# A decoder block with mLSTM and S5 branches and squared-ReLU feed-forward

A Trainium2 kernel in Tile, and a series of changes to it. Each change is traced through the code, then its result is given.

The kernel normalises 1040 rows in `ln0_pipe`, keeps them transposed as `hT_hi` and `hT_lo`, and walks a list of weight jobs whose matmuls are interleaved with convolution, mLSTM and S5 steps from `lanes`. `mm3` builds each fp32 product from three F32R matmuls that accumulate in one PSUM tile. After the branches are mixed, `wo_mm`, `ln1_norm` and `ln1_tr` produce the `ACC` and `H1` tiles, and a loop over 32 feed-forward tiles runs `up_mm` and adds `dn_mm` results into the eight `ACC` tiles before `tail` normalises and stores them. Many SBUF tiles share the 30 slots of pool `big` under tag `s`, while the streamed feed-forward weights, except up tile 0, use small tags of pool `ffn`. The framework derives waits from the recorded accesses, hands out the slots of a tag in the order of first writes, and takes a slot back after the tile's last access.

## The inputs

The reference program's inputs, by name, type and shape:

~~~text
x: float32 [1, 1024, 1024]
meta_tokens: float32 [16, 1024]
ln0_g: float32 [1024]
ln0_b: float32 [1024]
w_in: float32 [1, 1024, 5640]
b_in: float32 [1, 5640]
qk_conv_w: float32 [1, 4, 1024]
qk_conv_b: float32 [1, 1024]
s5_lambda_re: float32 [1, 32, 64]
s5_lambda_im: float32 [1, 32, 64]
s5_log_dt: float32 [1, 32]
s5_b_re: float32 [1, 32, 64, 16]
s5_b_im: float32 [1, 32, 64, 16]
s5_c_re: float32 [1, 32, 16, 64]
s5_c_im: float32 [1, 32, 16, 64]
s5_d: float32 [1, 512]
s5_w_glu: float32 [1, 512, 2048]
m_norm_g: float32 [1, 1024]
m_w_out: float32 [1, 1024, 1024]
w_o: float32 [1, 1024, 1024]
ln1_g: float32 [1, 1024]
ln1_b: float32 [1, 1024]
w_up: float32 [1, 1024, 4096]
b_up: float32 [1, 4096]
w_down: float32 [1, 4096, 1024]
ln2_g: float32 [1, 1024]
ln2_b: float32 [1, 1024]
~~~

## The kernel

This version passes the check below. Parts that the changes do not touch are left out, as marked.

~~~python
import math
from contextlib import ExitStack
import numpy as np
import concourse.bass as bass
import concourse.tile as tile
from concourse import mybir
from concourse._compat import with_exitstack
F32 = mybir.dt.float32
F32R = mybir.dt.float32r
I32 = mybir.dt.int32
AF = mybir.ActivationFunctionType
OP = mybir.AluOpType
P = 128
D = 1024
KT = D // P
SEQ = 1024
META = 16
LEN = SEQ + META
HEADS = 4
DK = 128
DV = 256
NCH = 9
NB = LEN // 8
FF = 4096
ALPHA = 2.0 ** 0.25
EPS = 1e-5
SLOT = 1056
NEG = -1.0e30
FAR = 30000.0
JU, JQ, JK, JO, JGS, JGM = 0, 4, 8, 12, 20, 28
# ... lines 31 to 35 left out
MAGIC = 1.5 * 2 ** 23
ORDER = "q0 q1 v0 q2 v1 o0 o1 q3 v2 o2 o3 u0 u1 u2 u3 v3 o4 o5 o6 o7 g0 g1 g2 g3 g4 g5 g6 g7 m0"
S5_START = "u0"
BLK = ((0, 256), (256, 640), (640, 1040))
HALF = ((0, 512), (512, 1024))
def rows0(t):
    return t * P, P if t < 8 else META
def chunk(c):
    return (0, META) if c == 0 else (META + (c - 1) * P, P)
class Lane:
    def __init__(self):
        self.q = []
        self.at = 0.0
    def add(self, gen):
        self.q.append(gen)
    def run(self, now):
        while self.q and self.at <= now:
            try:
                d = next(self.q[0])
                self.at = (self.at if now == float("inf") else max(self.at, now)) + d
            except StopIteration:
                self.q.pop(0)
    def step(self):
        while self.q:
            try:
                next(self.q[0])
                return
            except StopIteration:
                self.q.pop(0)
    def drain(self):
        self.run(float("inf"))
        self.at = 0.0
@with_exitstack
def decoder_block(
    ctx: ExitStack, tc: tile.TileContext,
    x, meta, ln0, wf, bf, wv0, wv, bv, bif, conv, wglu, mng, wmo, wo, ln1, ln1r, wup, bup, wdn, ln2r, ln0r,
    s5l, s5b, s5c, s5d, out,
):
    nc = tc.nc
    v_, a_, g_, t_ = nc.vector, nc.scalar, nc.gpsimd, nc.tensor
    const = ctx.enter_context(tc.tile_pool(name="const", bufs=1, side="left"))
    big = ctx.enter_context(tc.tile_pool(name="big", bufs=30, side="left"))
    psum = ctx.enter_context(tc.tile_pool(name="psum", bufs=1, space=bass.MemoryType.PSUM))
    dram = ctx.enter_context(tc.tile_pool(name="dram", bufs=1, space=bass.MemoryType.DRAM))
    mid_ctx = ExitStack()
    mid = mid_ctx.enter_context(tc.tile_pool(name="mid", bufs=1, side="left"))
    h8_ctx = ExitStack()
    h8 = h8_ctx.enter_context(tc.tile_pool(name="h8", bufs=1, side="right"))
    def slot(name, dt=F32):
        return big.tile([P, SLOT], dt, tag="s", name=name)
    def mmps(name="mm"):
        return psum.tile([P, 512], F32, tag="mm", bufs=5, name=name)
    def sdps(name="sd"):
        return psum.tile([P, 512], F32, tag="sd", bufs=3, name=name)
    def f32(ap):
        return ap.bitcast(F32)
    def row_bcast(src, n, off=0):
        return bass.AP(tensor=src.tensor, offset=src.offset + off, ap=[[0, P], [1, n]])
    lanes = {"ml": Lane(), "cv": Lane(), "s5": Lane(), "s5c": Lane(), "s5g": Lane()}
    clock = [0.0]
    def pump(dt):
        clock[0] += dt
        for l in lanes.values():
            l.run(clock[0])
    jp = const.tile([P, P], I32, name="jp")
    g_.iota(jp, pattern=[[1, P]], base=0, channel_multiplier=-1)
    ident = const.tile([P, P], F32, name="ident")
    v_.tensor_scalar(ident, jp, 0.0, None, op0=OP.is_equal)
    mask = const.tile([P, P], F32, name="mask")
    v_.tensor_scalar(mask, jp, 0.0, FAR, op0=OP.is_lt, op1=OP.mult)
    eps_t = const.tile([P, 1], F32, name="eps_t")
    v_.memset(eps_t, EPS)
    hpi_t = const.tile([P, 1], F32, name="hpi_t")
    v_.memset(hpi_t, math.pi / 2)
    ln0t = const.tile([P, 2, KT], F32, name="ln0t")
    bft = const.tile([P, 36], F32, name="bft")
    ln1t = const.tile([P, 2, KT], F32, name="ln1t")
    bupt = const.tile([P, 32], F32, name="bupt")
    convt = const.tile([P, 8, 5], F32, name="convt")
    mngt = const.tile([P, 8], F32, name="mngt")
    def rsqrt(var, n, pre, pool):
        y = pool.tile([P, 16], F32, tag="rs_y", bufs=4, name=pre + "y")[:, :n]
        u = pool.tile([P, 16], F32, tag="rs_u", bufs=4, name=pre + "u")[:, :n]
        a_.activation(y, var, AF.Sqrt, bias=eps_t[:, 0:1])
        v_.reciprocal(y, y)
        v_.scalar_tensor_tensor(u, var, EPS, y, op0=OP.add, op1=OP.mult)
        v_.tensor_tensor(u, u, y, op=OP.mult)
        v_.tensor_scalar(u, u, -0.5, 1.5, op0=OP.mult, op1=OP.add)
        v_.tensor_tensor(y, y, u, op=OP.mult)
        return y
    def row_stats(src, pre, pool):
        st = pool.tile([P, 2, 6], F32, tag="ln_st", bufs=3, name=pre + "st")
        mv = pool.tile([P, 2], F32, tag="ln_mv", bufs=4, name=pre + "mv")
        for i in range(2):
            v_.bn_stats(st[:, i, :], src[:, i * 512:(i + 1) * 512])
        v_.bn_aggr(mv, st.rearrange("p a b -> p (a b)"))
        return mv, rsqrt(mv[:, 1:2], 1, pre, pool)
    class Job:
        def __init__(self, loads, run):
            self.loads, self.run = loads, run
            self.raw, self.w, self.tag, self.ran = None, None, None, set()
    ring = [None]
    def load_w(job):
        job.raw = []
        for src, n in job.loads:
            r = slot("wraw") if ring[0] is None else ring[0].tile([P, 1024], F32, tag="wr", bufs=3, name="wraw")
            nc.sync.dma_start(r[:, :n], src)
            job.raw.append(r)
# ... lines 144 to 157 left out
    def mm3(ps, terms, every=2):
        n = len(terms)
        dt = 3 * every * max(0.108, ps.shape[-1] / 2400.0)
        for i, (ah, al, bh, bl) in enumerate(terms):
            t_.matmul(ps, ah, bh, start=(i == 0), stop=False)
            t_.matmul(ps, ah, bl, start=False, stop=False)
            t_.matmul(ps, al, bh, start=False, stop=(i == n - 1))
            if i % every == every - 1:
                pump(dt)
    def next_split(jobs, i):
        if i + 1 < len(jobs) and jobs[i + 1].w is None:
            split_w(jobs[i + 1])
    hT_hi = h8.tile([P, KT, LEN], F32R, name="hT_hi")
    hT_lo = h8.tile([P, KT, LEN], F32R, name="hT_lo")
    ah_dr = dram.tile([SEQ, D], F32, name="ah_dr")
    all_jobs = []
    def fm_run(blocks, base, evac, done=None):
        def one(job, bi):
            (wh, wl), = job.w
            c0, c1 = blocks[bi]
            ps = mmps()
            mm3(ps[:, :c1 - c0],
                [(wh[:, k * P:(k + 1) * P], wl[:, k * P:(k + 1) * P],
                  hT_hi[:, k, base + c0:base + c1], hT_lo[:, k, base + c0:base + c1]) for k in range(KT)])
            evac(bi, c0, c1, ps[:, :c1 - c0])
        def run(job):
            for bi in range(len(blocks)):
                if bi in job.ran:
                    continue
                one(job, bi)
                if bi == 0:
                    job.after()
            if done:
                done()
        return run, one
    def fm_job(idx, blocks, base, evac, done=None):
        run, one = fm_run(blocks, base, evac, done)
        all_jobs.append(Job([(wf[idx].rearrange("p k f -> p (k f)"), KT * P)], run))
        all_jobs[-1].one = one
    IF = mid.tile([P, 2, NCH, HEADS], F32, name="IF")
    bift = const.tile([P, 8], F32, name="bift")
    acol = mid.tile([P, 36], F32, name="acol")
    ecol = mid.tile([P, 36], F32, name="ecol")
    grow_dr = dram.tile([36, P], F32, name="grow_dr")
    wrow_dr = dram.tile([36, P], F32, name="wrow_dr")
    QK, VT, HM, HMREADY = {}, {}, {}, set()
    def qk_job(h, isk):
        st = {}
        ci = h + 4 * isk
        def evac(bi, c0, c1, ps):
            if bi == 0:
                st["pre"] = slot("cpre")
                v_.memset(st["pre"][:, 0:3], 0.0)
            a_.activation(st["pre"][:, 3 + c0:3 + c1], ps, AF.Identity, bias=bft[:, JQ + ci:JQ + ci + 1])
        def done():
            lanes["cv"].add(conv_steps(st["pre"]))
        def conv_steps(pre):
# ... lines 215 to 222 left out
            yield 1.2
            r = slot("kT" if isk else "qT")
            v_.scalar_tensor_tensor(r[:, :LEN], y[:, :LEN], DK ** -0.5 if isk else 1.0, pre[:, :LEN],
                                    op0=OP.mult, op1=OP.mult)
            QK[h, isk] = r
            yield 0.5
        fm_job(JQ + ci, BLK, 0, evac, done)
    def v_job(h):
        W = 264 if h == 0 else 256
        if h == 0:
            loads = [(wv0[:, 4 * i:4 * i + 4].rearrange("p k f -> p (k f)"), 4 * W) for i in range(2)]
        else:
            loads = [(wv[h - 1, :, 4 * i:4 * i + 4].rearrange("p k f -> p (k f)"), 4 * W) for i in range(2)]
        def run(job):
            bvt = mid.tile([P, DV], F32, tag="bvt", bufs=1, name="bvt")
# ... lines 238 to 241 left out
            v0 = mid.tile([P, 258], F32, tag="v0", bufs=2, name="v0")
# ... lines 243 to 265 left out
    def gates():
        with ExitStack() as gc:
            pool = [slot("gts"), slot("gts")]
            cnt = [0]
            def gt(name, n=P, rows=36):
                i = cnt[0]
                cnt[0] += 1
                return pool[i // 8][:rows, (i % 8) * P:(i % 8) * P + n]
# ... lines 274 to 295 left out
            row = mid.tile([1, 112], F32, name="row")
            mrow = mid.tile([1, 40], F32, name="mrow")
# ... lines 298 to 323 left out
    def bcast_row(dst, src, h):
        nc.sync.dma_start(dst[:, 0:META], bass.AP(tensor=src.tensor, offset=src.offset + h * P,
                                                  ap=[[0, P], [1, META]]))
        nc.sync.dma_start(dst[:, META:LEN].rearrange("p (c s) -> p c s", s=P),
                          bass.AP(tensor=src.tensor, offset=src.offset + (4 + h) * P,
                                  ap=[[0, P], [4 * P, NCH - 1], [1, P]]))
    def mlstm(h):
# ... lines 331 to 338 left out
        dec = mid.tile([P, 16], F32, tag="dec", bufs=2, name="dec")
# ... lines 340 to 350 left out
        def A(c):
            c0, n = chunk(c)
            if c < NCH - 1:
                ps = sdps("pk")
                t_.transpose(ps[:n, :DK], kT[:, c0:c0 + n], ident)
                kws[c] = mid.tile([P, DK], F32, tag="kw", bufs=2, name="kw")
                a_.activation(kws[c][:n], ps[:n, :DK], AF.Copy, scale=gB[:n, c0 + n - 1:c0 + n])
            if c > 0:
                ps = sdps("pS")
                t_.matmul(ps[:, :P], kT[:, c0:c0 + n], qT[:, c0:c0 + n], start=True, stop=True)
                sws[c] = mid.tile([P, P], F32, tag="sw", bufs=2, name="sw")
                v_.tensor_tensor(sws[c], ps[:, :P], gB[:, c0:c0 + n], op=OP.mult)
        nrm = {}
        def B(c):
            c0, n = chunk(c)
            if c > 0:
                pn = sdps("pn")
                t_.matmul(pn[:, :257], qi[:, c0:c0 + n], Cs[c][:, :257], start=True, stop=False)
                t_.matmul(pn[:, :257], sws[c], vt[c][:, :257], start=False, stop=True)
            if c < NCH - 1:
                pu = sdps("pu")
                t_.matmul(pu[:, :257], kws[c][:n], vt[c][:n, :257], start=True, stop=True)
                Cs[c + 1] = mid.tile([P, 258], F32, tag="C", bufs=2, name="C")
                if c == 0:
                    v_.tensor_copy(Cs[1][:, :257], pu[:, :257])
                else:
                    v_.scalar_tensor_tensor(Cs[c + 1][:, :257], Cs[c][:, :257], dec[:, c:c + 1], pu[:, :257],
                                            op0=OP.mult, op1=OP.add)
            if c > 0:
                i = (c - 1) % 4
                if i == 0:
                    nrm[(c - 1) // 4] = (slot("hraw"), mid.tile([P, 4, 2], F32, tag="hmv", bufs=2, name="hmv"))
                hraw, mv = nrm[(c - 1) // 4]
                hr = hraw[:, i * DV:(i + 1) * DV]
                dd = mid.tile([P, 2], F32, tag="dd", bufs=3, name="dd")
                st = mid.tile([P, 6], F32, tag="hst", bufs=3, name="hst")
# ... lines 387 to 423 left out
    us_dr = dram.tile([512, 8, NB], F32, name="us_dr")
    ys_dr = dram.tile([4, P, 8, P], F32, name="ys_dr")
    def u_job(i):
        st = {}
        def evac(bi, c0, c1, ps):
            if bi == 0:
                st["u"] = slot("uT")
            o = st["u"][:, :LEN].rearrange("p (j c) -> p c j", j=8)
            a_.activation(o[:, c0 // 8:c1 // 8, :], ps.rearrange("p (c j) -> p c j", j=8), AF.Identity,
                          bias=bft[:, JU + i:JU + i + 1])
        def done():
            nc.sync.dma_start(us_dr[i * P:(i + 1) * P].rearrange("p j c -> p (j c)"), st["u"][:, :LEN])
            UD.add(i)
            lanes["s5c"].add(s5_consts(i))
            lanes["s5"].add(s5_batch(i))
# ... lines 439 to 456 left out
    def cmul(eng, orr, oi, ar, ai, br, bi, t1, t2):
        eng.tensor_tensor(t1, ar, br, op=OP.mult)
        eng.tensor_tensor(t2, ai, bi, op=OP.mult)
        eng.tensor_tensor(orr, t1, t2, op=OP.subtract)
        eng.tensor_tensor(t1, ar, bi, op=OP.mult)
        eng.tensor_tensor(t2, ai, br, op=OP.mult)
        eng.tensor_tensor(oi, t1, t2, op=OP.add)
    def s5_pre():
        def t16(name):
            return mid.tile([P, 16], F32, name="s5_" + name)
        lam = mid.tile([P, 3, 16], F32, name="s5_lam")
# ... lines 468 to 472 left out
        dtl = mid.tile([32, 16], F32, name="s5_d")
        nc.sync.dma_start(dtl, s5d)
        S5["d"] = dtl
        eye = mid.tile([32, 16], F32, name="s5_eye")
        S5["eye"] = eye
        v_.tensor_tensor(eye, ident[:32, 0:16], ident[:32, 16:32], op=OP.add)
        S5["ni"] = mid.tile([P, 16], I32, name="s5_ni")
# ... lines 480 to 503 left out
        E = es[:, 0:288].rearrange("p (r e q) -> p r e q", r=2, q=16)
        ER = es[:, 288:544].rearrange("p (r e q) -> p r e q", r=2, q=16)
# ... lines 506 to 511 left out
        p8 = mid.tile([P, 2, 16], F32, name="s5_p8")
# ... lines 513 to 546 left out
        def v3(ap):
            return ap.rearrange("p (a b) -> p a b", b=16)
# ... lines 549 to 554 left out
    GEL = {}
    def s5_consts(b):
        E, ER = S5["E"], S5["ER"]
        q0 = 4 * b
        def B4(ri):
            return S5["bb"][:, ri * 256 + q0 * 16:ri * 256 + (q0 + 4) * 16].rearrange("p (q h) -> p q h", h=16)
        def C4(ri):
            return S5["bc"][:, 512 + ri * 256 + q0 * 16:512 + ri * 256 + (q0 + 4) * 16].rearrange(
                "p (q h) -> p q h", h=16)
        def E4(x, ri):
            return x[:, ri, :, q0:q0 + 4].rearrange("p e q -> p q e")
        Pt, tm = slot("s5P"), slot("s5tm")
        sh = [P, 4, 8, 16]
        def v4(ap):
            return ap.rearrange("p (q e h) -> p q e h", q=4, h=16)
# ... lines 570 to 598 left out
        BD = [Rr[:, 576:704].rearrange("p (q g h) -> p q g h", q=4, h=16),
# ... lines 600 to 614 left out
        for q in range(4):
            o = ps[:32, q * P:(q + 1) * P]
            t_.matmul(o, Rr[:, 576 + q * 32:576 + q * 32 + 32], Rr[:, q * 144:q * 144 + P], start=True, stop=False)
            t_.matmul(o, Rr[:, 704 + q * 32:704 + q * 32 + 32], Ri[:, q * 144:q * 144 + P], start=False, stop=True)
        a_.activation(Kt, ps[:32, :], AF.Copy)
        for q in range(4):
# ... lines 621 to 631 left out
        T = slot("s5T")
# ... lines 633 to 650 left out
    def u_load(b):
        U = slot("s5U")
        uv = U[:, :8 * NB].rearrange("p (g c) -> p g c", g=8)
        for j in range(8):
            src = us_dr[b * P:(b + 1) * P, j, :].rearrange("(g h) c -> h g c", h=16)
            nc.sync.dma_start(uv[16 * j:16 * j + 16], src)
        S5["u", b] = U
        return U
    def s5_batch(b):
        U = S5["u", b] if ("u", b) in S5 else u_load(b)
# ... lines 661 to 666 left out
        Z = slot("s5Z")
        for q in range(4):
            ps = sdps("s5z")
            for ri in range(2):
                for g2 in range(2):
                    t_.matmul(ps[64 * g2:64 * g2 + 64, ri * 130:ri * 130 + 130],
                              Mi[:, ri * 512 + q * P + 64 * g2:ri * 512 + q * P + 64 * g2 + 64],
                              uv[:, 2 * q + g2, :], start=True, stop=True)
            a_.activation(Z[:, 0:1040].rearrange("p (r q c) -> p r q c", r=2, q=4)[:, :, q, :],
                          ps[:, 0:260].rearrange("p (r c) -> p r c", r=2), AF.Copy)
# ... lines 677 to 693 left out
        def mid4(ap):
            return ap.rearrange("p (q c) -> p q c", q=4)[:, :, 1:129]
# ... lines 696 to 710 left out
        Y = slot("s5Y")
        for hf in range(2):
            ps = sdps("s5y")
            for q in range(4):
# ... lines 715 to 717 left out
                o = ps[:, gi * P:(gi + 1) * P]
                t_.matmul(o, Mx[:, g * P:(g + 1) * P], uv[:, g, 2:130], start=True, stop=False)
                t_.matmul(o, Rr[rows, q * 144 + 16:q * 144 + 144], Z[rows, q * P:(q + 1) * P],
                          start=False, stop=False)
                t_.matmul(o, Ri[rows, q * 144 + 16:q * 144 + 144], Z[rows, 512 + q * P:512 + (q + 1) * P],
                          start=False, stop=True)
                if gi == 1:
                    yield 2.6
# ... lines 726 to 744 left out
    HMO = {}
    hm_dr = dram.tile([KT, P, D], F32, name="hm_dr")
    def o_job(f):
        def evac(bi, c0, c1, ps):
            if bi == 0:
                o_job.s = slot("osig")
            a_.activation(o_job.s[:, c0:c1], ps, AF.Sigmoid, bias=bft[:, JO + f:JO + f + 1])
            v_.tensor_tensor(HM[f][:, c0:c1], HM[f][:, c0:c1], o_job.s[:, c0:c1], op=OP.mult)
        def done():
            nc.sync.dma_start(hm_dr[f], HM.pop(f)[:, :D])
        fm_job(JO + f, HALF, META, evac, done)
    def hmo_load():
        rs = {}
        for k in range(KT + 2):
            if k < KT:
                rs[k] = slot("hmr")
                nc.sync.dma_start(rs[k][:, :D], hm_dr[k])
            if k >= 2:
                HMO[k - 2] = split_act(rs.pop(k - 2), "hmo")
            yield 0.6
    def split_act(src, name, n=1024):
        hi, lo = slot(name + "h", F32R), slot(name + "l", F32R)
        a_.activation(hi[:, :n], src[:, :n], AF.Copy)
        v_.tensor_tensor(lo[:, :n], src[:, :n], f32(hi[:, :n]), op=OP.subtract)
        return hi, lo
    MIX, SG, SGM = {}, {}, {}
    def gs_job(f):
        def evac(bi, c0, c1, ps):
            if bi == 0:
                SG[f] = slot("sgs")
            a_.activation(SG[f][:, c0:c1], ps, AF.Sigmoid, bias=bft[:, JGS + f:JGS + f + 1])
        fm_job(JGS + f, HALF, META, evac)
    def glu_job(f):
        def run(job):
# ... lines 779 to 785 left out
            for zz in (1, 0):
                for bi, (c0, c1) in enumerate(HALF):
# ... lines 788 to 793 left out
                    if zz:
                        a_.activation(z2[:, c0:c1], ps, AF.Sigmoid)
                        if bi == 0:
                            job.after()
                    else:
                        v_.tensor_tensor(z2[:, c0:c1], ps, z2[:, c0:c1], op=OP.mult)
                        v_.tensor_tensor(MIX[f][:, c0:c1], z2[:, c0:c1], MIX[f][:, c0:c1], op=OP.mult)
        all_jobs.append(Job([(wglu[f].rearrange("p k z f -> p (k z f)"), 1024)], run))
    def gm_job(f):
        def evac(bi, c0, c1, ps):
            if bi == 0:
                SGM[f] = slot("sgm")
            a_.activation(SGM[f][:, c0:c1], ps, AF.Sigmoid, bias=bft[:, JGM + f:JGM + f + 1])
        fm_job(JGM + f, HALF, META, evac)
# ... lines 808 to 825 left out
    def ln0_load(t):
        c0, n = rows0(t)
        xt = slot("x0")
        if t == 0:
            nc.sync.dma_start(xt[:META, :D], meta)
            nc.sync.dma_start(xt[META:, :D], x[0:P - META, :])
        else:
            nc.sync.dma_start(xt[:n, :D], x[c0 - META:c0 - META + n, :])
        return xt
    def mm_one(job, bi):
        job.one(job, bi)
        job.ran.add(bi)
    def ln0_pipe(xs, jobs):
        L, lo_todo, blocks = {}, [], []
        ready = {1: 0, 4: 1, 8: 2}
        for it in range(NCH + 2):
            A, B, C = it, it - 1, it - 2
# ... lines 843 to 854 left out
                                  scale=ln0t[:, 0, k:k + 1], bias=ln0t[:, 1, k:k + 1])
                def ev(k):
                    v_.tensor_scalar(h3[:, k, :n], pss[k // 4][:, (k % 4) * P:(k % 4) * P + n],
                                     ln0t[:, 0, k:k + 1], ln0t[:, 1, k:k + 1], op0=OP.mult, op1=OP.add)
                vq = [lambda k=k: ev(k) for k in (2, 3, 7)]
            if B >= 0 and B < NCH:
                nB = rows0(B)[1]
                mv, y, u = L.pop(B)
                v_.reciprocal(y, y)
            if A < NCH:
                nA = rows0(A)[1]
                xa = xs[A]
                st = mid.tile([P, 2, 6], F32, tag="ln_st", bufs=3, name="st0")
                v_.bn_stats(st[:nA, 0, :], xa[:nA, 0:512])
            if B >= 0 and B < NCH:
                v_.scalar_tensor_tensor(u, mv[:nB, 1:2], EPS, y, op0=OP.add, op1=OP.mult)
            if A < NCH:
                v_.bn_stats(st[:nA, 1, :], xa[:nA, 512:1024])
            if B >= 0 and B < NCH:
                v_.tensor_tensor(u, u, y, op=OP.mult)
            if A < NCH:
                mvA = mid.tile([P, 2], F32, tag="ln_mv", bufs=4, name="mv0")
                v_.bn_aggr(mvA[:nA], st[:nA].rearrange("p a b -> p (a b)"))
                yA = mid.tile([P, 16], F32, tag="rs_y", bufs=4, name="y0")[:nA, :1]
                uA = mid.tile([P, 16], F32, tag="rs_u", bufs=4, name="u0")[:nA, :1]
                a_.activation(yA, mvA[:nA, 1:2], AF.Sqrt, bias=eps_t[:nA, 0:1])
                L[A] = (mvA, yA, uA)
            if vq:
                vq.pop(0)()
            if B >= 0 and B < NCH:
                v_.tensor_scalar(u, u, -0.5, 1.5, op0=OP.mult, op1=OP.add)
            if vq:
                vq.pop(0)()
            if B >= 0 and B < NCH:
                v_.tensor_tensor(y, y, u, op=OP.mult)
            if vq:
                vq.pop(0)()
            if B >= 0 and B < NCH:
                v_.tensor_scalar(xs[B][:nB, :D], xs[B][:nB, :D], mv[:nB, 0:1], y, op0=OP.subtract, op1=OP.mult)
            if C >= 0:
                a_.activation(hT_hi[:, :, c0:c0 + n], h3[:, :, :n], AF.Copy)
                g_.tensor_tensor(hT_lo[:, :, c0:c0 + n], h3[:, :, :n], f32(hT_hi[:, :, c0:c0 + n]), op=OP.subtract)
            if lo_todo:
                lo_todo.pop(0)()
            if it < len(jobs):
                lo_todo.append(split_w(jobs[it], True))
            if blocks:
                mm_one(*blocks.pop(0))
            if C in ready and ready[C] < 2:
                blocks += [(j, ready[C]) for j in jobs]
        for bb in blocks:
            mm_one(*bb)
    def ln0_ah(t, xt):
        c0, n = rows0(t)
        r = META if t == 0 else 0
        g_.tensor_tensor(xt[:n, :D], xt[:n, :D], gB0[:n, :D], op=OP.mult)
        g_.tensor_tensor(xt[:n, :D], xt[:n, :D], bB0[:n, :D], op=OP.add)
        nc.sync.dma_start(ah_dr[c0 - META + r:c0 - META + n, :], xt[r:n, :D])
    for w in ORDER.split():
        n, i = w[0], int(w[1:])
        if n == "q":
            qk_job(i, 0)
            qk_job(i, 1)
        elif n == "v":
            v_job(i)
        elif n == "u":
            u_job(i)
        elif n == "o":
            o_job(i)
        elif n == "g":
            gs_job(i)
        else:
            gm_job(i)
        all_jobs[-1].tag = w
    for f in range(KT):
        glu_job(f)
    NM = 1
    for f in range(KT):
        if f + NM < KT:
            gm_job(f + NM)
        if f == 0:
            all_jobs[-1].tag = "hmo"
        ym_job(f)
    for i, j in enumerate(all_jobs):
        j.after = (lambda i=i: next_split(all_jobs, i))
    xs = {}
    for t in range(3):
        xs[t] = ln0_load(t)
    for t in (0, 1, 2, 3):
        load_w(all_jobs[t])
        xs[3 + t] = ln0_load(3 + t)
    nc.sync.dma_start(convt, conv)
    nc.sync.dma_start(mngt, mng)
    nc.sync.dma_start(bift, row_bcast(bif, 8))
    xs[7], xs[8] = ln0_load(7), ln0_load(8)
    with tc.manual_schedule():
        ln0_pipe(xs, all_jobs[:4])
    nc.sync.dma_start(gB0[:, :D], row_bcast(ln0r, D, 0))
    nc.sync.dma_start(bB0[:, :D], row_bcast(ln0r, D, D))
    g_.tensor_scalar(gB0[:, :D], gB0[:, :D], ALPHA, None, op0=OP.mult)
    g_.tensor_scalar(bB0[:, :D], bB0[:, :D], ALPHA, None, op0=OP.mult)
    for t in range(NCH):
        ln0_ah(t, xs.pop(t))
    nc.sync.dma_start(ln1t, ln1)
    nc.sync.dma_start(bupt, bup)
    jobs = all_jobs
    for i, j in enumerate(jobs):
        if j.raw is None and j.w is None:
            load_w(j)
        if j.w is None:
            split_w(j)
        if j.ran:
            next_split(jobs, i)
        for d in (1, 2):
            if i + d < len(jobs) and jobs[i + d].raw is None and jobs[i + d].w is None:
                load_w(jobs[i + d])
        if j.tag == S5_START:
            lanes["s5c"].add(s5_pre())
        if j.tag and j.tag[0] == "o":
            while int(j.tag[1:]) not in HMREADY:
                lanes["cv"].drain()
                lanes["ml"].step()
        if j.tag == "hmo":
            for l in lanes.values():
                l.drain()
            mid_ctx.close()
            ring_ctx = ExitStack()
            ring[0] = ring_ctx.enter_context(tc.tile_pool(name="ring", bufs=1, side="left"))
            lanes["s5"].add(hmo_load())
        j.run(j)
        j.w = None
    ring_ctx.close()
    ext_ctx = ExitStack()
    ext = ext_ctx.enter_context(tc.tile_pool(name="ext", bufs=1, side="left"))
    wo_hi = h8.tile([P, KT, LEN], F32R, tag="hT_hi", name="wo_hi")
    wo_lo = h8.tile([P, KT, LEN], F32R, tag="hT_lo", name="wo_lo")
    for k in range(KT):
        r = slot("woraw")
        nc.sync.dma_start(r[:, :D], wo[k * P:(k + 1) * P, :])
        a_.activation(wo_hi[:, k, :D], r[:, :D], AF.Copy)
        v_.tensor_tensor(wo_lo[:, k, :D], r[:, :D], f32(wo_hi[:, k, :D]), op=OP.subtract)
    g1B = ext.tile([P, D], F32, tag="e", bufs=3, name="g1B")
    b1B = ext.tile([P, D], F32, tag="e", bufs=3, name="b1B")
    nc.sync.dma_start(g1B, row_bcast(ln1r, D, 0))
    nc.sync.dma_start(b1B, row_bcast(ln1r, D, D))
    g_.tensor_scalar(g1B, g1B, ALPHA, None, op0=OP.mult)
    g_.tensor_scalar(b1B, b1B, ALPHA, None, op0=OP.mult)
    MH, ACC, H1 = {}, {}, {}
    def mix_split(t):
        hi, lo = slot("mxh", F32R), slot("mxl", F32R)
        for k in range(KT):
            a_.activation(hi[:, k * P:(k + 1) * P], MIX[k][:, t * P:(t + 1) * P], AF.Copy)
            v_.tensor_tensor(lo[:, k * P:(k + 1) * P], MIX[k][:, t * P:(t + 1) * P],
                             f32(hi[:, k * P:(k + 1) * P]), op=OP.subtract)
        MH[t] = (hi, lo)
    def ah_load(t):
        ACC[t] = slot("acc")
        nc.sync.dma_start(ACC[t][:, :D], ah_dr[t * P:(t + 1) * P, :])
    def wo_mm(t):
        hi, lo = MH.pop(t)
        for c0, c1 in HALF:
            ps = mmps()
            mm3(ps, [(hi[:, k * P:(k + 1) * P], lo[:, k * P:(k + 1) * P], wo_hi[:, k, c0:c1], wo_lo[:, k, c0:c1])
                     for k in range(KT)])
            v_.tensor_tensor(ACC[t][:, c0:c1], ps, ACC[t][:, c0:c1], op=OP.add)
    def ln1_norm(t):
        acc = ACC[t]
        mv, y = row_stats(acc, "l1", const)
        v_.tensor_scalar(acc[:, :D], acc[:, :D], mv[:, 0:1], y, op0=OP.subtract, op1=OP.mult)
    def ln1_tr(t):
        acc = ACC[t]
        hf = slot("hf")
        h4 = hf[:, :D].rearrange("p (k s) -> p k s", k=KT)
        half, cc = t // 4, (t % 4) * P
        if t % 4 == 0:
            H1[half] = [(slot("h1h", F32R), slot("h1l", F32R)) for _ in range(4)]
        for kk in range(2):
            ps = sdps("ln1")
            for i in range(4):
                t_.transpose(ps[:, i * P:(i + 1) * P], acc[:, (kk * 4 + i) * P:(kk * 4 + i + 1) * P], ident)
            for i in range(4):
                k = kk * 4 + i
                if i < 2:
                    a_.activation(h4[:, k, :], ps[:, i * P:(i + 1) * P], AF.Identity, scale=ln1t[:, 0, k:k + 1],
                                  bias=ln1t[:, 1, k:k + 1])
                else:
                    v_.tensor_scalar(h4[:, k, :], ps[:, i * P:(i + 1) * P], ln1t[:, 0, k:k + 1],
                                     ln1t[:, 1, k:k + 1], op0=OP.mult, op1=OP.add)
            for kp in range(2):
                hi, lo = H1[half][2 * kk + kp]
                k = 4 * kk + 2 * kp
                o_h = hi[:, :D].rearrange("p (a s) -> p a s", a=2)[:, :, cc:cc + P]
                o_l = lo[:, :D].rearrange("p (a s) -> p a s", a=2)[:, :, cc:cc + P]
                a_.activation(o_h, h4[:, k:k + 2, :], AF.Copy)
                v_.tensor_tensor(o_l, h4[:, k:k + 2, :], f32(o_h), op=OP.subtract)
    def ln1_acc(t):
        g_.tensor_tensor(ACC[t][:, :D], ACC[t][:, :D], g1B, op=OP.mult)
        g_.tensor_tensor(ACC[t][:, :D], ACC[t][:, :D], b1B, op=OP.add)
    NT = FF // P
    ffn = [None]
    WU, WD, ACT = {}, {}, {}
    def up_load(i):
        if i < 1:
            WU[i] = slot("wur0")[:, :D]
            nc.sync.dma_start(WU[i], wup[i].rearrange("p k f -> p (k f)"))
            return
        r = ffn[0].tile([P, D], F32, tag="wur", bufs=2, name="wur")
        nc.sync.dma_start(r, wup[i].rearrange("p k f -> p (k f)"))
        WU[i] = r
    def up_split(i):
        r = WU[i]
        if i < 1:
            hi, lo = slot("wuh0", F32R)[:, :D], slot("wul0", F32R)[:, :D]
        else:
            hi = ffn[0].tile([P, D], F32R, tag="wuh", bufs=2, name="wuh")
            lo = ffn[0].tile([P, D], F32R, tag="wul", bufs=2, name="wul")
        a_.activation(hi, r, AF.Copy)
        v_.tensor_tensor(lo, r, f32(hi), op=OP.subtract)
        WU[i] = (hi, lo)
    def dn_load(i):
        r = ffn[0].tile([P, D], F32, tag="wdr", bufs=2, name="wdr")
        nc.sync.dma_start(r, wdn[i * P:(i + 1) * P, :])
        WD[i] = r
    def dn_split(i):
        r = WD[i]
        hi = ffn[0].tile([P, D], F32R, tag="wdh", bufs=4, name="wdh")
        lo = ffn[0].tile([P, D], F32R, tag="wdl", bufs=4, name="wdl")
        a_.activation(hi, r, AF.Copy)
        v_.tensor_tensor(lo, r, f32(hi), op=OP.subtract)
        WD[i] = (hi, lo)
    def up_mm(i, which=(0, 1)):
        hi, lo = WU[i]
        if 0 in which:
            ACT[i] = slot("acth", F32R), slot("actl", F32R)
        ah, al = ACT[i]
        for bi, (c0, c1) in enumerate(HALF):
            if bi not in which:
                continue
            ps = mmps()
            terms = []
            for k in range(KT):
                th, tl = H1[bi][k // 2]
                s = slice((k % 2) * 512, (k % 2) * 512 + 512)
                terms.append((hi[:, k * P:(k + 1) * P], lo[:, k * P:(k + 1) * P], th[:, s], tl[:, s]))
            mm3(ps, terms)
            r = ext.tile([P, D], F32, tag="e", bufs=3, name="relu")
            a_.activation(r[:, 0:512], ps, AF.Relu, bias=bupt[:, i:i + 1])
            v_.tensor_tensor(r[:, 512:1024], r[:, 0:512], r[:, 0:512], op=OP.mult)
            a_.activation(ah[:, c0:c1], r[:, 512:1024], AF.Copy)
            v_.tensor_tensor(al[:, c0:c1], r[:, 512:1024], f32(ah[:, c0:c1]), op=OP.subtract)
        if 1 in which:
            WU.pop(i)
    def dn_mm(b, nb, last):
        n = 0
        for t in range(8):
            for c0, c1 in HALF:
                ps = mmps() if n % 8 < 5 else sdps()
                n += 1
                terms = []
                for i in range(b, b + nb):
                    ah, al = ACT[i]
                    wh, wl = WD[i]
                    terms.append((ah[:, t * P:(t + 1) * P], al[:, t * P:(t + 1) * P], wh[:, c0:c1], wl[:, c0:c1]))
                mm3(ps, terms)
                v_.tensor_tensor(ACC[t][:, c0:c1], ps, ACC[t][:, c0:c1], op=OP.add)
            if last:
                tail(t)
    fin = {}
    def tail(t):
        acc = ACC[t]
        mv, y = row_stats(acc, "l2", const)
        for c0, c1 in HALF:
            v_.scalar_tensor_tensor(acc[:, c0:c1], acc[:, c0:c1], mv[:, 0:1], fin["g"][:, c0:c1],
                                    op0=OP.subtract, op1=OP.mult)
        for c0, c1 in HALF:
            if t == 7:
                v_.scalar_tensor_tensor(acc[:, c0:c1], acc[:, c0:c1], y, fin["b"][:, c0:c1],
                                        op0=OP.mult, op1=OP.add)
            else:
                a_.activation(acc[:, c0:c1], acc[:, c0:c1], AF.Copy, scale=y)
                g_.tensor_tensor(acc[:, c0:c1], acc[:, c0:c1], fin["b"][:, c0:c1], op=OP.add)
            nc.sync.dma_start(out[t * P:(t + 1) * P, c0:c1], acc[:, c0:c1])
    mix_split(0)
    mix_split(1)
    ah_load(0)
    for t in range(8):
        if t + 1 < 8:
            ah_load(t + 1)
        wo_mm(t)
        if t == 0:
            for tt in range(2, 8):
                mix_split(tt)
            MIX.clear()
        ln1_norm(t)
        if t > 0:
            ln1_tr(t - 1)
            ln1_acc(t - 1)
        if t == 4:
            up_load(0)
        if t == 6:
            up_split(0)
    h8_ctx.close()
    ffn[0] = ctx.enter_context(tc.tile_pool(name="ffn", bufs=1, side="right"))
    up_load(1)
    up_mm(0, (0,))
    ln1_tr(7)
    ln1_acc(7)
    dn_load(0)
    dn_load(1)
    for i in range(NT):
        if i + 1 < NT:
            up_split(i + 1)
        if i + 2 < NT:
            up_load(i + 2)
        dn_split(i)
        if i + 2 < NT:
            dn_load(i + 2)
        if i == NT - 1:
            fin["g"], fin["b"] = slot("g2B"), slot("b2B")
            nc.sync.dma_start(fin["g"][:, :D], row_bcast(ln2r, D, 0))
            nc.sync.dma_start(fin["b"][:, :D], row_bcast(ln2r, D, D))
        up_mm(i, (1,) if i < 1 else (0, 1))
        if i % 2 == 0 and 2 <= i < NT - 2:
            dn_mm(i - 2, 2, False)
            for ii in (i - 2, i - 1):
                ACT.pop(ii)
                WD.pop(ii)
    H1.clear()
    dn_mm(NT - 4, 4, True)
    ext_ctx.close()
_IN_SHAPES = None
def _lay_out(inputs):
    a = {k: np.asarray(v) for k, v in inputs.items()}
    def tiles(w):
        k, n = w.shape
        return np.ascontiguousarray(w.reshape(k // P, P, n // P, P).transpose(2, 1, 0, 3))
    def cols(vec):
        return np.ascontiguousarray(vec.reshape(-1, P).T)
    w, b = a["w_in"][0], a["b_in"][0]
    feat = np.r_[0:1536, 2560:3584, 3592:5640]
    vcol = w[:, 1536:2560].reshape(KT, P, HEADS, DV).transpose(2, 1, 0, 3)
    gate = w[:, 3584:3592].reshape(KT, P, 8).transpose(1, 0, 2)
    g = {}
    g["x"] = a["x"][0]
    g["meta"] = a["meta_tokens"]
    g["ln0"] = np.stack([cols(a["ln0_g"]), cols(a["ln0_b"])], 1)
    g["wf"] = tiles(w[:, feat])
    g["bf"] = cols(b[feat])
    g["wv0"] = np.concatenate([vcol[0], gate], 2)
    g["wv"] = vcol[1:]
    g["bv"] = b[1536:2560]
    g["bif"] = b[3584:3592]
    g["conv"] = np.concatenate([a["qk_conv_w"][0], a["qk_conv_b"][0][None]], 0).reshape(5, 8, P).transpose(2, 1, 0)
    g["wglu"] = a["s5_w_glu"][0].reshape(4, P, 2, KT, P).transpose(3, 1, 0, 2, 4)
    g["mng"] = cols(a["m_norm_g"][0])
    g["wmo"] = tiles(a["m_w_out"][0])
    g["wo"] = a["w_o"][0]
    g["ln1"] = np.stack([cols(a["ln1_g"][0]), cols(a["ln1_b"][0])], 1)
    g["ln1r"] = np.concatenate([a["ln1_g"], a["ln1_b"]], 0)
    g["wup"] = tiles(a["w_up"][0])
    g["bup"] = cols(a["b_up"][0])
    g["wdn"] = a["w_down"][0]
    g["ln2r"] = np.concatenate([a["ln2_g"], a["ln2_b"]], 0)
    g["ln0r"] = np.stack([a["ln0_g"], a["ln0_b"]], 0)
    def pairs(z):
        return z.reshape((16, 2, 64) + z.shape[2:]).swapaxes(0, 1).swapaxes(1, 2).reshape((P, 16) + z.shape[2:])
    ldt = np.repeat(a["s5_log_dt"][0][:, None], 64, 1)
    g["s5l"] = np.stack([pairs(a["s5_lambda_re"][0]), pairs(a["s5_lambda_im"][0]), pairs(ldt)], 1)
    g["s5b"] = np.stack([pairs(a["s5_b_re"][0]), pairs(a["s5_b_im"][0])], 1).reshape(P, 512)
    g["s5c"] = np.stack([pairs(a["s5_c_re"][0].swapaxes(1, 2)), pairs(a["s5_c_im"][0].swapaxes(1, 2))],
                        1).reshape(P, 512)
    g["s5d"] = a["s5_d"][0].reshape(16, 32).T
    return {k: np.ascontiguousarray(z) for k, z in g.items()}
_ORDER = ["x", "meta", "ln0", "wf", "bf", "wv0", "wv", "bv", "bif", "conv", "wglu", "mng", "wmo", "wo", "ln1", "ln1r",
          "wup", "bup", "wdn", "ln2r", "ln0r", "s5l", "s5b", "s5c", "s5d"]
def kernel(**inputs):
    import concourse.bacc as _bacc
    from concourse.bass_utils import run_bass_kernel_spmd as _run
    laid = _lay_out(inputs)
    nc = _bacc.Bacc("TRN2", target_bir_lowering=False, num_devices=1)
    arrays, args = {}, []
    for name in _ORDER:
        z = laid[name]
        arrays[f"in_{name}_dram"] = z
        args.append(nc.dram_tensor(f"in_{name}_dram", z.shape, mybir.dt.from_np(z.dtype), kind="ExternalInput").ap())
    args.append(nc.dram_tensor("out_0_dram", (SEQ, D), F32, kind="ExternalOutput").ap())
    with tile.TileContext(nc, schedule_with_timeline_sim=True) as tc:
        decoder_block(tc, *args)
    r = _run(nc, [arrays], core_ids=[0])
    return r.results[0]["out_0_dram"].reshape(1, SEQ, D)
~~~

## The check

Each version is built for the chip and then run in the instruction-level simulator with its race detector on. The run must end, and the outputs must be finite and agree with the reference within bounds. A version can fail by a data race (a PSUM bank conflict among them), a semaphore race, a deadlock, NaN or inf, wrong values, a read of memory that it has not written, or a refusal by the build. The simulator fills memory that was never written with NaN and refuses most reads of bytes that still belong to an earlier tile. Tile gives a tile its slot at its first write; tiles of one tag take their slots in the order in which the code first writes them, while other ready work may be reordered; a deadlock over slots is found when the kernel is built.

## Change 1, to the kernel above

~~~diff
--- before.py
+++ after.py
@@ -1054,7 +1054,7 @@
     ffn = [None]
     WU, WD, ACT = {}, {}, {}
     def up_load(i):
-        if i < 1:
+        if i < 2:
             WU[i] = slot("wur0")[:, :D]
             nc.sync.dma_start(WU[i], wup[i].rearrange("p k f -> p (k f)"))
             return
@@ -1063,7 +1063,7 @@
         WU[i] = r
     def up_split(i):
         r = WU[i]
-        if i < 1:
+        if i < 2:
             hi, lo = slot("wuh0", F32R)[:, :D], slot("wul0", F32R)[:, :D]
         else:
             hi = ffn[0].tile([P, D], F32R, tag="wuh", bufs=2, name="wuh")
@@ -1151,18 +1151,20 @@
             ln1_acc(t - 1)
         if t == 4:
             up_load(0)
+            up_load(1)
         if t == 6:
             up_split(0)
+            up_split(1)
     h8_ctx.close()
     ffn[0] = ctx.enter_context(tc.tile_pool(name="ffn", bufs=1, side="right"))
-    up_load(1)
     up_mm(0, (0,))
+    up_mm(1, (0,))
     ln1_tr(7)
     ln1_acc(7)
     dn_load(0)
     dn_load(1)
     for i in range(NT):
-        if i + 1 < NT:
+        if 1 < i + 1 < NT:
             up_split(i + 1)
         if i + 2 < NT:
             up_load(i + 2)
@@ -1173,7 +1175,7 @@
             fin["g"], fin["b"] = slot("g2B"), slot("b2B")
             nc.sync.dma_start(fin["g"][:, :D], row_bcast(ln2r, D, 0))
             nc.sync.dma_start(fin["b"][:, :D], row_bcast(ln2r, D, D))
-        up_mm(i, (1,) if i < 1 else (0, 1))
+        up_mm(i, (1,) if i < 2 else (0, 1))
         if i % 2 == 0 and 2 <= i < NT - 2:
             dn_mm(i - 2, 2, False)
             for ii in (i - 2, i - 1):
@@ -1238,7 +1240,7 @@
         arrays[f"in_{name}_dram"] = z
         args.append(nc.dram_tensor(f"in_{name}_dram", z.shape, mybir.dt.from_np(z.dtype), kind="ExternalInput").ap())
     args.append(nc.dram_tensor("out_0_dram", (SEQ, D), F32, kind="ExternalOutput").ap())
-    with tile.TileContext(nc, schedule_with_timeline_sim=True) as tc:
+    with tile.TileContext(nc) as tc:
         decoder_block(tc, *args)
     r = _run(nc, [arrays], core_ids=[0])
     return r.results[0]["out_0_dram"].reshape(1, SEQ, D)
~~~

The change loads and splits up tile 1 from `big` beside tile 0, runs its first half before `ln1_tr(7)`, and drops `schedule_with_timeline_sim=True`. Two things are to be checked: whether the 30 slots of `big` cover every tile live from `up_mm(0, (0,))` through `ln1_tr(7)`, and whether the build finds a valid order, the `tc.manual_schedule()` block included, without the timeline option.

When `up_mm(0, (0,))` has written its outputs, `big` holds eight `acc` tiles, 16 `h1h` and `h1l` tiles, four `wuh0` and `wul0` tiles of `WU[0]` and `WU[1]`, and `acth` and `actl` of `ACT[0]`: 8 + 16 + 4 + 2 = 30. `up_mm(1, (0,))` then first writes two more tiles for `ACT[1]`, and behind them in the same tag `ln1_tr(7)` writes `hf`.

`ACC` lives until `tail`, `H1` until the last `up_mm`, `WU[0]` and `WU[1]` until their second halves, `ACT[0]` until `dn_mm(0, 2)`. A second half reads both 512-column blocks of each `H1[1]` tile, and columns 384 to 511 of each block come from `ln1_tr(7)` through `hf`. So `acth` of `ACT[1]` waits for one of the 30, `hf` waits behind it, and every release waits for `hf`.

`tc.manual_schedule()` wraps only `ln0_pipe(xs, all_jobs[:4])`, which uses none of these tiles. With or without the timeline option, first writes of one tag keep code order, so no valid order exists and the build deadlocks.

Verdict: it deadlocks.

Result: the version deadlocked.

~~~text
DeadlockException: Deadlock detected!
Tile sd_8495 (needed by I-8496, InstMatmult from kernel.py::162) is waiting for a slot of tag 'sd' (without tag= or offset=, a tile's tag is its name) of pool 'psum' (bufs=3); all of that tag's slots are held by ln1_8261, ln1_8274, sd_8487.
Tile acth_8228 (needed by I-8258, InstActivation from kernel.py::1103) is waiting for a slot of tag 's' of pool 'big' (bufs=30); all of that tag's slots are held by acc_7309, acc_7311, acc_7487, acc_7592, acc_7689, acc_7786, acc_7887, acc_7992, acth_8196, actl_8197, h1h_7556, h1h_7558, h1h_7560, h1h_7562, h1h_7956, h1h_7958, h1h_7960, h1h_7962, h1l_7557, h1l_7559, h1l_7561, h1l_7563, h1l_7957, h1l_7959, h1l_7961, h1l_7963, wuh0_8089, wuh0_8093, wul0_8090, wul0_8094.
[cut]
~~~

## Change 2, to the kernel above

~~~diff
--- before.py
+++ after.py
@@ -1063,7 +1063,7 @@
         WU[i] = r
     def up_split(i):
         r = WU[i]
-        if i < 1:
+        if i < 2:
             hi, lo = slot("wuh0", F32R)[:, :D], slot("wul0", F32R)[:, :D]
         else:
             hi = ffn[0].tile([P, D], F32R, tag="wuh", bufs=2, name="wuh")
~~~

The change makes `up_split(1)` take its `hi` and `lo` tiles from `big` instead of `ffn`, while `up_load(1)` still loads into `wur`. Two things are to be checked: whether `big` has two slots for `WU[1]` while `ACC`, `H1`, `WU[0]` and `ACT[0]` are live, and whether the `[:, :D]` views of `wuh0` and `wul0` give `up_mm(1)` the data it expects.

`up_split(1)` is called at `i = 0` of the loop, after `ln1_tr(7)`. Ahead of it `big` holds eight `acc` tiles, 16 `H1` tiles, two of `WU[0]`, two of `ACT[0]` and `hf`: 29. `wuh0` takes the thirtieth slot and `wul0` the one that `hf` returns; the last readers of `hf` write only `H1` tiles that already have slots. `up_mm(0, (1,))` needs no new slot of `big` and returns the two of `WU[0]`, which serve `ACT[1]`. `up_mm(1)` returns the two of `WU[1]`, which serve `ACT[2]`: 24 + 6 = 30, until `dn_mm(0, 2)` returns four. Each wait ends in work that needs no further slot of `big`.

`slot` makes a tile of 1056 columns, and `[:, :D]` selects columns 0 to 1023. The load fills `wur` with 1024 columns, the activation writes all of `hi`, and the subtraction all of `lo`. `up_mm` reads `hi[:, k * P:(k + 1) * P]` for `k` from 0 to 7, ending at column 1023. Every column read was written, and the recorded accesses order load, split and matmul.

Verdict: it passes the check.

Result: the version passed the check.

## Change 3, on top of change 2

~~~diff
--- before.py
+++ after.py
@@ -1054,7 +1054,7 @@
     ffn = [None]
     WU, WD, ACT = {}, {}, {}
     def up_load(i):
-        if i < 1:
+        if i < 2:
             WU[i] = slot("wur0")[:, :D]
             nc.sync.dma_start(WU[i], wup[i].rearrange("p k f -> p (k f)"))
             return
@@ -1085,7 +1085,11 @@
     def up_mm(i, which=(0, 1)):
         hi, lo = WU[i]
         if 0 in which:
-            ACT[i] = slot("acth", F32R), slot("actl", F32R)
+            if i == 1:
+                ACT[i] = (ffn[0].tile([P, D], F32R, tag="wdh", bufs=4, name="acth"),
+                          ffn[0].tile([P, D], F32R, tag="wdl", bufs=4, name="actl"))
+            else:
+                ACT[i] = slot("acth", F32R), slot("actl", F32R)
         ah, al = ACT[i]
         for bi, (c0, c1) in enumerate(HALF):
             if bi not in which:
@@ -1149,20 +1153,20 @@
         if t > 0:
             ln1_tr(t - 1)
             ln1_acc(t - 1)
-        if t == 4:
-            up_load(0)
-        if t == 6:
-            up_split(0)
+        if t in (5, 6):
+            up_load(t - 5)
+        if t in (6, 7):
+            up_split(t - 6)
     h8_ctx.close()
     ffn[0] = ctx.enter_context(tc.tile_pool(name="ffn", bufs=1, side="right"))
-    up_load(1)
     up_mm(0, (0,))
+    up_mm(1, (0,))
     ln1_tr(7)
     ln1_acc(7)
     dn_load(0)
     dn_load(1)
     for i in range(NT):
-        if i + 1 < NT:
+        if 1 < i + 1 < NT:
             up_split(i + 1)
         if i + 2 < NT:
             up_load(i + 2)
@@ -1173,7 +1177,7 @@
             fin["g"], fin["b"] = slot("g2B"), slot("b2B")
             nc.sync.dma_start(fin["g"][:, :D], row_bcast(ln2r, D, 0))
             nc.sync.dma_start(fin["b"][:, :D], row_bcast(ln2r, D, D))
-        up_mm(i, (1,) if i < 1 else (0, 1))
+        up_mm(i, (1,) if i < 2 else (0, 1))
         if i % 2 == 0 and 2 <= i < NT - 2:
             dn_mm(i - 2, 2, False)
             for ii in (i - 2, i - 1):
~~~

The change loads and splits up tiles 0 and 1 through `big`, runs both first halves before `ln1_tr(7)`, and places `ACT[1]` under tags `wdh` and `wdl`. Two things are to be checked: whether four buffers per tag serve `ACT[1]` and the `WD` tiles until `dn_mm(0, 2)`, and whether `big` has a slot for `hf` in `ln1_tr(7)` beside all its live tiles.

`up_mm(1, (0,))` takes one slot of `wdh` and one of `wdl` for `ACT[1]`. `dn_split(0)`, `dn_split(1)` and `dn_split(2)` take three more of each, so four are held when `dn_mm(0, 2)` comes at `i = 2`. That call returns `ACT[1]`, `WD[0]` and `WD[1]`, and the next claim is `dn_split(3)` at `i = 3`. Four buffers per tag suffice.

In `big`, eight `acc` tiles, 16 `H1` tiles, four `wuh0` and `wul0` tiles for `WU[0]` and `WU[1]`, and the two tiles of `ACT[0]` make 30. `ln1_tr(7)` follows and writes `slot("hf")`, the thirty-first.

`WU[0]` is released by `up_mm(0, (1,))` and `WU[1]` by `up_mm(1, (1,))`. Both read `H1[1]` across 512 columns, and the last 128 of them are written in `ln1_tr(7)` from `hf`. `ACT[0]` waits for `dn_mm(0, 2)`, which needs those same second halves; `H1` and `ACC` live longer still. `hf` needs a slot that is freed only after `hf` has been used, so the build deadlocks.

Verdict: it deadlocks.

Result: the version deadlocked.

~~~text
DeadlockException: Deadlock detected!
Tile wur_8653 (needed by I-8654, InstDMACopy from kernel.py::1062) is waiting for a slot of tag 'wur' (without tag= or offset=, a tile's tag is its name) of pool 'ffn' (bufs=2); all of that tag's slots are held by wur_8377, wur_8579.
Tile hf_8260 (needed by I-8266, InstActivation from kernel.py::1038) is waiting for a slot of tag 's' of pool 'big' (bufs=30); all of that tag's slots are held by acc_7309, acc_7311, acc_7487, acc_7592, acc_7689, acc_7786, acc_7883, acc_7990, acth_8196, actl_8197, h1h_7556, h1h_7558, h1h_7560, h1h_7562, h1h_7952, h1h_7954, h1h_7956, h1h_7958, h1l_7557, h1l_7559, h1l_7561, h1l_7563, h1l_7953, h1l_7955, h1l_7957, h1l_7959, wuh0_8089, wuh0_8188, wul0_8090, wul0_8189.
[cut]
~~~

## Change 4, on top of change 2

~~~diff
--- before.py
+++ after.py
@@ -1054,7 +1054,7 @@
     ffn = [None]
     WU, WD, ACT = {}, {}, {}
     def up_load(i):
-        if i < 1:
+        if i < 2:
             WU[i] = slot("wur0")[:, :D]
             nc.sync.dma_start(WU[i], wup[i].rearrange("p k f -> p (k f)"))
             return
@@ -1149,20 +1149,20 @@
         if t > 0:
             ln1_tr(t - 1)
             ln1_acc(t - 1)
-        if t == 4:
-            up_load(0)
-        if t == 6:
-            up_split(0)
+        if t in (5, 6):
+            up_load(t - 5)
+        if t in (6, 7):
+            up_split(t - 6)
     h8_ctx.close()
     ffn[0] = ctx.enter_context(tc.tile_pool(name="ffn", bufs=1, side="right"))
-    up_load(1)
     up_mm(0, (0,))
+    up_mm(1, (0,))
     ln1_tr(7)
     ln1_acc(7)
     dn_load(0)
     dn_load(1)
     for i in range(NT):
-        if i + 1 < NT:
+        if 1 < i + 1 < NT:
             up_split(i + 1)
         if i + 2 < NT:
             up_load(i + 2)
~~~

The change loads and splits up tiles 0 and 1 through `big` and calls `up_mm(1, (0,))` before `ln1_tr(7)`, keeping the loop's `up_mm` call. Two things are to be checked: whether the `ACT[1]` that `dn_mm(0, 2)` reads has both halves written, and whether the 30 slots of `big` cover all tiles live from `up_mm(0, (0,))` through `ln1_tr(7)`.

`up_mm(1, (0,))` sets `ACT[1]` to a new pair and writes only columns 0 to 511; it does not reach `WU.pop(i)`, which needs `1 in which`. At `i = 1` the loop calls `up_mm(1, (0, 1))`, because `(1,) if i < 1 else (0, 1)` is unchanged. That call replaces `ACT[1]` with a second pair and writes both halves, and this pair is what `dn_mm(0, 2)` reads. The early half is wasted work, and the data would be complete.

For `big`, count eight `acc`, 16 `H1`, four `wuh0` and `wul0`, and two for `ACT[0]`: 30 of 30. The next first write of the tag is `acth` of the early `ACT[1]`, and `hf` of `ln1_tr(7)` stands behind it.

In code order, a slot returns first from `WU[0]`, after `up_mm(0, (1,))`. That call reads `H1[1]` columns 384 to 511, which `ln1_tr(7)` writes from `hf`. `WU[1]`, `ACT[0]`, `H1` and `ACC` also wait for a second half. `acth` waits for `WU[0]`, `WU[0]` for `hf`, and `hf` for its turn behind `acth`. The circle is closed, and the build deadlocks.

Verdict: it deadlocks.

Result: the version deadlocked.

~~~text
DeadlockException: Deadlock detected!
Tile sd_8527 (needed by I-8528, InstMatmult from kernel.py::162) is waiting for a slot of tag 'sd' (without tag= or offset=, a tile's tag is its name) of pool 'psum' (bufs=3); all of that tag's slots are held by ln1_8261, ln1_8274, sd_8519.
Tile wur_8685 (needed by I-8686, InstDMACopy from kernel.py::1062) is waiting for a slot of tag 'wur' (without tag= or offset=, a tile's tag is its name) of pool 'ffn' (bufs=2); all of that tag's slots are held by wur_8409, wur_8611.
Tile wuh_8607 (needed by I-8609, InstActivation from kernel.py::1071) is waiting for a slot of tag 'wuh' (without tag= or offset=, a tile's tag is its name) of pool 'ffn' (bufs=2); all of that tag's slots are held by wuh_8331, wuh_8405.
[cut]
~~~

## Change 5, to the kernel above

~~~diff
--- before.py
+++ after.py
@@ -1085,7 +1085,11 @@
     def up_mm(i, which=(0, 1)):
         hi, lo = WU[i]
         if 0 in which:
-            ACT[i] = slot("acth", F32R), slot("actl", F32R)
+            if i < 2:
+                ACT[i] = (ffn[0].tile([P, D], F32R, tag="wdh", bufs=4, name="acth"),
+                          ffn[0].tile([P, D], F32R, tag="wdl", bufs=4, name="actl"))
+            else:
+                ACT[i] = slot("acth", F32R), slot("actl", F32R)
         ah, al = ACT[i]
         for bi, (c0, c1) in enumerate(HALF):
             if bi not in which:
~~~

The change allocates `ACT[0]` and `ACT[1]` from `ffn` under tags `wdh` and `wdl`, four buffers each, instead of from `big`. Two things are to be checked: whether `dn_split(2)` can obtain its buffers with `dn_mm(0, 2)` free to run first if it must, and whether both halves of `ACT[0]` stay intact in their buffers until `dn_mm(0, 2)` has read them.

The first writes of `wdh` come in this order: `ACT[0]` in `up_mm(0, (0,))`, `WD[0]` at `i = 0`, then `WD[1]` and `ACT[1]` at `i = 1`. That fills four buffers, and `wdl` follows the same order. `dn_split(2)` at `i = 2` needs a fifth. `dn_mm(0, 2)` stands later in the code but of the `wdh` and `wdl` tiles reads only `ACT[0]`, `ACT[1]`, `WD[0]` and `WD[1]`. `up_mm(2)` between them takes its outputs from `big`, where 24 `ACC` and `H1` tiles leave room, and reads `WU[2]`, not `WD[2]`. Both can therefore run while `dn_split(2)` waits; `dn_mm(0, 2)` then returns all four buffers of each tag.

`up_mm(0, (0,))` writes columns 0 to 511 of `ACT[0]`. `up_mm(0, (1,))` lacks `0 in which`, fetches the same pair by `ah, al = ACT[i]`, and writes columns 512 to 1023. `dn_mm(0, 2)` reads eight slices of 128, which are exactly these columns. A slot is released only after all accessors of its tile, so no `WD` tile can overwrite `ACT[0]` earlier.

Verdict: it passes the check.

Result: the version passed the check.
